# A change to a kernel

A Trainium2 kernel in raw Bass. Each change is traced through the code before it is run; then its result is given, and at the end why.

## The inputs

From the reference program:

~~~python
D_MODEL = 2048
BATCH = 1
SEQ = 256
DEPTH = 1
DEC_BATCH = 8
DEC_SEQ = 8
PAST_LEN = 2048
PAGE_SIZE = 128
NORM_EPS = 1e-6
RWKV_HEAD_DIM = 64
RWKV_WIDTH = D_MODEL // 2
RWKV_HEADS = RWKV_WIDTH // RWKV_HEAD_DIM
W_LORA = 96
A_LORA = 96
G_LORA = 256
RWKV_PROJ = 3 * RWKV_WIDTH + W_LORA + A_LORA + G_LORA
RWKV_GN_EPS = 64e-5
V_DIM = 128
MLA_WIDTH = D_MODEL - RWKV_WIDTH
MLA_HEADS = MLA_WIDTH // V_DIM
Q_LORA = 512
KV_LORA = 256
NOPE_DIM = 128
ROPE_DIM = 64
ROPE_THETA = 10000.0
MLA_SCALE = (NOPE_DIM + ROPE_DIM) ** -0.5
Q_BLOCK = 128
IN_PROJ = RWKV_PROJ + Q_LORA + KV_LORA + ROPE_DIM
MIX_WIDTH = RWKV_WIDTH + MLA_WIDTH
MEM_TOKENS = 256
MEM_HEADS = 4
MEM_HEAD_DIM = 128
MEM_WIDTH = MEM_HEADS * MEM_HEAD_DIM
MEM_SCALE = MEM_HEAD_DIM ** -0.5
N_GROUPS = 4
EXPERTS_PER_GROUP = 8
N_EXPERTS = N_GROUPS * EXPERTS_PER_GROUP
TOP_K = 2
EXPERT_FF = 512
MOE_BLOCK = 128
kernel_name = "hymba_rwkv7_mla_hmoe_step"
F32 = jnp.float32
~~~

The reference program's inputs, by name, type and shape:

~~~text
x_prompt: float32 [1, 256, 2048]
x_sample: float32 [8, 8, 2048]
mem_prompt: float32 [1, 256, 2048]
cache_kv_latent: float32 [1, 160, 128, 256]
cache_k_rope: float32 [1, 160, 128, 64]
cache_mem_k: float32 [1, 8, 256, 4, 128]
cache_mem_v: float32 [1, 8, 256, 4, 128]
state_rwkv: float32 [1, 8, 16, 64, 64]
state_rwkv_shift: float32 [1, 8, 3520]
page_table: int32 [8, 16]
ln_mix_g: float32 [1, 2048]
w_in: float32 [1, 2048, 4352]
rwkv_mu: float32 [1, 3520]
rwkv_w0: float32 [1, 1024]
rwkv_w_w2: float32 [1, 96, 1024]
rwkv_a0: float32 [1, 1024]
rwkv_w_a2: float32 [1, 96, 1024]
rwkv_w_g2: float32 [1, 256, 1024]
rwkv_k_k: float32 [1, 1024]
rwkv_k_a: float32 [1, 1024]
rwkv_r_k: float32 [1, 16, 64]
rwkv_gn_g: float32 [1, 1024]
rwkv_gn_b: float32 [1, 1024]
mla_q_norm_g: float32 [1, 512]
mla_w_qb: float32 [1, 512, 1536]
mla_kv_norm_g: float32 [1, 256]
mla_w_kvb: float32 [1, 256, 2048]
w_out: float32 [1, 2048, 2048]
ln_mem_g: float32 [1, 2048]
mem_norm_g: float32 [1, 2048]
w_mq: float32 [1, 2048, 512]
w_mk: float32 [1, 2048, 512]
w_mv: float32 [1, 2048, 512]
w_mo: float32 [1, 512, 2048]
ln_moe_g: float32 [1, 2048]
w_router_c: float32 [1, 2048, 4]
b_router_c: float32 [1, 4]
w_router_f: float32 [1, 2048, 32]
b_router_f: float32 [1, 32]
w_gate: float32 [1, 32, 2048, 512]
w_up: float32 [1, 32, 2048, 512]
w_down: float32 [1, 32, 512, 2048]
final_norm_g: float32 [2048]
~~~

## The kernel

This version passes the check below. Parts that the changes do not touch are left out, as marked.

~~~python
import math
from contextlib import ExitStack
import concourse.bass as bass
import numpy as np
from concourse import mybir
F32 = mybir.dt.float32
I32 = mybir.dt.int32
ALU = mybir.AluOpType
ACT = mybir.ActivationFunctionType
AX = mybir.AxisListType
D = 2048
DT = D // 128
# ... lines 13 to 113 left out
def load_front(nc, d, S):
    with ExitStack() as ctx:
        sb = lambda n, s, t=F32: ctx.enter_context(nc.sbuf_tensor(n, s, t))
        ps = lambda n, s=(128, 512): ctx.enter_context(nc.psum_tensor(n, list(s), F32))
# ... lines 118 to 267 left out
def project_in(nc, d, S, outs):
    total = len(IN_TILES)
    MIXED = [s for s, (t, _, _) in enumerate(IN_TILES) if t < 28]
    with ExitStack() as ctx:
        sem = lambda n: S.semaphore(nc, "in_" + n)
        sb = lambda n, s, t=F32: ctx.enter_context(nc.sbuf_tensor(n, s, t))
        ps = lambda n: ctx.enter_context(nc.psum_tensor(n, [128, 512], F32))
# ... lines 275 to 534 left out
    both = lambda m, q, e: [((m, q, h), e) for h in range(2)]
# ... lines 536 to 578 left out
        S.arena = sb("rw_arena", [128, sum(w for _, w in names)])
        S.at_X, S.at_solve = at["X"], at["solve"]
# ... lines 581 to 607 left out
        S.nn = flat("X", 0, 4096).rearrange("p (c j n) -> p c j n", c=NCH, j=HP)
        assert at["epos"] == at["cum"] + FULL and HP * 336 >= 2560 and at["tmp"] == at["bb"] + FULL and FULL + 1536 == 4096
        S.y = y = S.al
# ... lines 611 to 616 left out
        bank = [ctx.enter_context(nc.psum_tensor(f"hb{i}", [128, 512], F32)) for i in range(8)]
# ... lines 618 to 1234 left out
def mla_project(nc, d, S, outs):
    with ExitStack() as ctx:
        sb = lambda n, s, t=F32: ctx.enter_context(nc.sbuf_tensor(n, s, t))
        ps = lambda n, s=(128, 512): ctx.enter_context(nc.psum_tensor(n, list(s), F32))
# ... lines 1239 to 1245 left out
        bank = [ps(f"p_proj{i}") for i in range(4)]; p_rot = [ps("p_rot0"), ps("p_rot1")]; p_tok = [ps("p_tok0"), ps("p_tok1")]
# ... lines 1247 to 1440 left out
def mla_prompt(nc, d, S):
    with ExitStack() as ctx:
        sb = lambda n, s, t=F32: ctx.enter_context(nc.sbuf_tensor(n, s, t))
        ps = lambda n, s=(128, 1024): ctx.enter_context(nc.psum_tensor(n, list(s), F32))
        sem = lambda n: S.semaphore(nc, n)
        score = sb("score_p", [128, 2, 4, SEQ]); prob = sb("prob_p", [128, 2, 4, SEQ]); probT = sb("probT_p", [128, 4, 2, 128])
# ... lines 1447 to 1449 left out
        turned = sem("p_turned"); ta = sem("p_turn_a"); made = sem("p_made"); ov = sem("p_out_v")
        GROUPS = [(i, q) for i in range(2) for q in range(2)]
        q_own = sb("q_of_samples", [128, 2, NB * 64]); qp_own = sb("qp_of_samples", [64, NB * 64]); q_apart = sem("q_of_samples_made"); q_spread = sem("q_spread")
        with nc.Block() as block:
# ... lines 1454 to 1467 left out
            def _(pool):
# ... lines 1469 to 1472 left out
                for b in range(NBUF - 1):
                    gather_pages(pool, d, S, b, last_row)
            @block.tensor
            def _(pe):
# ... lines 1477 to 1489 left out
                for g, (i, q) in enumerate(GROUPS):
# ... lines 1491 to 1501 left out
                    for x in range(4):
                        if x % 2 == 0:
                            pe.wait_ge(ta, 2 * g + x // 2 + 1)
                        for ci in range(2):
                            for b in range(i + 1):
                                ins = pe.matmul(p_o[:, 512 * ci + 128 * x:512 * ci + 128 * x + 128], S.c_tok[:, b, 128 * ci:128 * ci + 128], probT[:, x, b, :], start=(b == 0), stop=(b == i))
# ... lines 1508 to 1531 left out
                    for c in parts:
                        if c == 0:
                            dve.wait_ge(S.lat_in[0], 16)
                        if c == 8:
                            dve.wait_ge(S.rope_in[0], 16)
                        turn_key_block(dve, S, 0, c, first_keys(S, c)).then_inc(S.key_turned, 1)
                def keep_out(g):
                    i, q = GROUPS[g]
                    dve.wait_ge(made, g + 1)
                    dve.tensor_copy(S.o_lat[:, :, 4 * q:4 * q + 4, 128 * i:128 * i + 128], p_o[:, :].rearrange("p (c x n) -> p c x n", c=2, x=4)).then_inc(ov, 1)
                largest(0)
                normalize(0)
                for g in range(4):
                    if g == 1:
                        turn_first_keys(range(0, 5))
                    if g == 2:
                        turn_first_keys(range(5, NCB))
                    if g < 3:
                        largest(g + 1)
                        normalize(g + 1)
                    keep_out(g)
            @block.scalar
            def _(act):
                def exponentials(g):
                    w = 128 * (GROUPS[g][0] + 1)
                    act.wait_ge(bias, g + 1)
                    if g >= 2:
                        act.wait_ge(turned, g - 1)
                    for x in range(4):
                        act.activation(prob[:, g % 2, x, 0:w], score[:, g % 2, x, 0:w], ACT.Exp, bias=stat[:, 1, g, x:x + 1], scale=MLA_SCALE,
                                       accum_out=stat[:, 2, g, x:x + 1]).then_inc(exped, 1)
                exponentials(0)
                for g, (i, q) in enumerate(GROUPS):
                    act.wait_ge(turned, g + 1)
                    if g >= 1:
                        act.wait_ge(made, g)
                    for u in range(2):
                        act.copy(probT[:, 2 * u:2 * u + 2, 0:i + 1, :], p_t[:, 512 * u:512 * u + 512].rearrange("p (x b n) -> p x b n", x=2, b=2)[:, :, 0:i + 1, :]).then_inc(ta, 1)
                    if g < 3:
                        exponentials(g + 1)
NBUF = 3
NCB = (KVL + ROPE) // 32
def page_buffers(nc, S, sb):
    S.lat = [sb(f"lat{i}", [128, NPG, KVL]) for i in range(NBUF)]; S.rope = [sb(f"rope{i}", [128, NPG, ROPE]) for i in range(NBUF)]
    S.key_turned = S.semaphore(nc, "k_turned")
    S.lat_in = [S.semaphore(nc, f"lat_in{i}") for i in range(NBUF)]; S.rope_in = [S.semaphore(nc, f"rope_in{i}") for i in range(NBUF)]
def first_keys(S, c):
    home, at = (S.lat[NBUF - 1], 512 * c) if c < 8 else (S.rope[NBUF - 1], 512 * (c - 8))
    return home[:, :, :].rearrange("p k n -> p (k n)")[:, at:at + 512]
def turn_key_block(dve, S, b, c, dst):
    src = S.lat[b % NBUF][:, :, 32 * c:32 * c + 32] if c < 8 else S.rope[b % NBUF][:, :, 32 * (c - 8):32 * (c - 8) + 32]
    return dve.transpose(dst.rearrange("p (k n) -> p k n", n=32), src)
def gather_pages(pool, d, S, b, last_row):
    for cache, dst, signal in ((d['cache_kv_latent'][0], S.lat, S.lat_in), (d['cache_k_rope'][0], S.rope, S.rope_in)):
        pool.indirect_dma_start(out=dst[b % NBUF][:, :, :].rearrange("p k n -> p (k n)"), out_offset=None, in_=cache.rearrange("i (r k) n -> (i r) (k n)", r=8),
                                in_offset=bass.IndirectOffsetOnAxis(ap=S.page_rows[:, b:b + 1], axis=0), bounds_check=last_row, oob_is_err=False).then_inc(signal[b % NBUF], 16)
def mla_sample(nc, d, S):
    with ExitStack() as ctx:
        sb = lambda n, s, t=F32: ctx.enter_context(nc.sbuf_tensor(n, s, t))
        ps = lambda n, s=(128, 512): ctx.enter_context(nc.psum_tensor(n, list(s), F32))
        sem = lambda n: S.semaphore(nc, n)
        lat = S.lat
        kT = sb("k_blocks", [128, NCB, NPG * 32])
        prob = sb("prob_s", [128, 8, 4, 32]); probT = S.probT_s
        new = sb("new_scores", [64, 64]); p_new = sb("p_new", [64, 64]); p_newT = sb("p_newT", [64, 64])
        stat = sb("stat_s", [128, 2, 10]); o_rows = sb("o_rows", [128, KVL])
        qs = sb("q_of_sample", [128, 2, MH, ND]); qps = sb("qp_of_sample", [64, MH, ND]); q_ready = sem("sq_ready")
        score_banks = ps("ps_s", (128, 2048))[:, :].rearrange("p (a n) -> p a n", a=4); p_s, p_n = score_banks[:, :, 0:256], score_banks[0:64, 0, 256:320]
        p_pt = ps("ps_pt", (128, 1024)); p_r = ps("ps_r"); p_o = ps("ps_o")
        key_turned = S.key_turned; key_used = sem("k_used"); scored = sem("s_scored"); chain = sem("s_chain"); bias = sem("s_bias")
        exped = sem("s_exped"); p_turned = sem("s_p_turned"); p_copied = sem("s_p_copied"); new_copied = sem("s_new_copied"); made = sem("s_made"); inverted = sem("s_inverted"); rows = sem("s_rows"); o_turned = sem("s_o_turned"); stored = sem("s_kept")
        with nc.Block() as block:
            @block.sync
            def _(sp):
                sp.wait_ge(scored, NB)
                sp.dma_start(S.raw_out, d['w_out'][0].rearrange("(t p) n -> p t n", p=128)[:, :, 0:128]).then_inc(S.raw_out_in[0], 16)
            @block.gpsimd
            def _(pool):
                last_row = pool.to_reg(NPHYS * 8 - 1)
                for b in range(NBUF - 1, NB):
                    if b < NBUF:
# ... lines 1613 to 1618 stand in the diff
                def past(b, parts):
                    for c in parts:
                        pe.wait_ge(key_turned, NCB * b + c + 1)
                        if c == 0 and b:
                            pe.wait_ge(exped, b)
                        keys = kT[:, c, :] if b else first_keys(S, c)
                        for half in range(2):
                            for a in range(4):
                                quad = slice(32 * a, 32 * a + 32)
                                ins = pe.matmul(p_s[64 * half:64 * half + 64, a, :], S.q_parts[c][quad, 64 * b:64 * b + 64], keys[quad, 256 * half:256 * half + 256], start=(c == 0), stop=(c == NCB - 1))
                        ins.then_inc(key_used, 1)
                def new_keys(b):
                    pe.wait_ge(q_ready, b + 1)
                    for ci in range(2):
                        pe.matmul(p_n, qs[:, ci, :, :].rearrange("p h t -> p (h t)"), S.c[:, ci, SEQ:T], start=(ci == 0), stop=False)
                    pe.matmul(p_n, qps[:, :, :].rearrange("p h t -> p (h t)"), S.kp[:, SEQ:T], start=False, stop=True).then_inc(scored, 1)
                def turn_rows(b):
                    pe.wait_ge(rows, b + 1)
                    if b:
                        pe.wait_ge(stored, b)
                    for ci in range(2):
                        ins = pe.matmul(p_r[:, 64 * ci:64 * ci + 64], o_rows[:, 128 * ci:128 * ci + 128], S.table("eye2"), start=True, stop=True)
                    ins.then_inc(o_turned, 1)
                def turn_probabilities(b):
                    pe.wait_ge(exped, b + 1)
                    if b:
# ... lines 1645 to 1651 stand in the diff
                            ins.then_inc(p_turned, 1)
# ... lines 1653 to 1660 stand in the diff
                        ch = slice(128 * half, 128 * half + 128)
                        ins = pe.matmul(p_o[64 * half:64 * half + 64, ch], p_newT[:, :], S.c_tok[0:64, 2, ch], start=False, stop=True)
                    ins.then_inc(made, 1)
                for b in range(NB):
                    past(b, range(NCB))
                    new_keys(b)
                    if b >= 2:
                        turn_rows(b - 2)
                    if b:
                        turn_probabilities(b - 1)
                        values(b - 1)
                turn_probabilities(NB - 1)
                turn_rows(NB - 2)
                values(NB - 1)
                turn_rows(NB - 1)
            @block.vector
            def _(dve):
                done = [0]
                def step(ins):
                    done[0] += 1
                    ins.then_inc(chain, 1)
                    dve.wait_ge(chain, done[0])
                def turn_keys(b, parts):
                    for c in parts:
                        if c == 0:
                            dve.wait_ge(S.lat_in[b % NBUF], 16 * (b // NBUF + 1))
                        if c == 8:
                            dve.wait_ge(S.rope_in[b % NBUF], 16 * (b // NBUF + 1))
                        if b >= 2:
                            dve.wait_ge(key_used, NCB * (b - 1) + c + 1)
                        turn_key_block(dve, S, b, c, kT[:, c, :]).then_inc(key_turned, 1)
                def largest(b):
                    st = lambda k, half=0: stat[64 * half:64 * half + 64, b % 2, k:k + 1]
                    dve.wait_ge(scored, b + 1)
                    dve.tensor_reduce(stat[:, b % 2, 0:1], p_s, AX.XY, ALU.max)
                    step(dve.tensor_tensor(new[:, :], p_n, S.table("own_causal")[0:64, 64 * b:64 * b + 64], ALU.add))
                    dve.tensor_copy(st(1), st(0, 1))
                    step(dve.tensor_reduce(st(2), new[:, :], AX.X, ALU.max))
                    step(dve.scalar_tensor_tensor(st(3), st(0), st(1), st(2), ALU.max, ALU.max))
                    dve.tensor_scalar(st(4), st(3), -MLA_SCALE, None, ALU.mult)
                    dve.tensor_scalar(st(4, 1), st(3), -MLA_SCALE, None, ALU.mult).then_inc(bias, 1)
                def sums(b):
                    st = lambda k, half=0: stat[64 * half:64 * half + 64, b % 2, k:k + 1]
                    dve.wait_ge(exped, b + 1)
                    step(dve.tensor_copy(st(7), st(5, 1)))
                    step(dve.scalar_tensor_tensor(st(8), st(5), st(7), st(6), ALU.add, ALU.add))
                    step(dve.reciprocal(st(9), st(8)))
                    dve.tensor_copy(st(9, 1), st(9)).then_inc(inverted, 1)
                def store(b):
                    dve.wait_ge(o_turned, b + 1)
                    dve.tensor_copy(S.o_lat[:, :, :, SEQ + ND * b:SEQ + ND * b + ND], p_r[:, 0:128].rearrange("p (c h t) -> p c h t", c=2, h=MH)).then_inc(stored, 1)
                turn_keys(1, range(0, 6))
                largest(0)
                turn_keys(1, range(6, NCB))
                for b in range(1, NB):
                    sums(b - 1)
                    largest(b)
                    if b >= 2:
                        store(b - 2)
                    if b + 1 < NB:
                        turn_keys(b + 1, range(NCB))
                sums(NB - 1)
                store(NB - 2)
                store(NB - 1)
            @block.scalar
            def _(act):
                def queries(b):
                    if b:
                        act.wait_ge(scored, b)
                    act.copy(qs[:, :, :, :].rearrange("p c h t -> p (c h) t"), S.q_lat[:, :, :, SEQ + ND * b:SEQ + ND * b + ND].rearrange("p c h t -> p (c h) t"))
                    act.copy(qps[:, :, :], S.q_pe[:, :, SEQ + ND * b:SEQ + ND * b + ND]).then_inc(q_ready, 1)
                def exponentials(b):
                    act.wait_ge(bias, b + 1)
                    if b:
                        act.wait_ge(p_turned, 3 * b)
                    act.activation(prob[:, :, :, :].rearrange("p j a k -> p a j k"), p_s.rearrange("p a (j k) -> p a j k", k=32), ACT.Exp, bias=stat[:, b % 2, 4:5], scale=MLA_SCALE, accum_out=stat[:, b % 2, 5:6])
                    act.activation(p_new[:, :], new[:, :], ACT.Exp, bias=stat[0:64, b % 2, 4:5], scale=MLA_SCALE, accum_out=stat[0:64, b % 2, 6:7]).then_inc(exped, 1)
# ... lines 1738 to 1746 stand in the diff
                    act.activation(o_rows[:, :], p_o[:, 0:KVL], ACT.Copy, scale=stat[:, b % 2, 9:10]).then_inc(rows, 1)
                queries(0)
                for b in range(NB):
                    if b >= 2:
                        scale_rows(b - 2)
                    if b:
                        copies(b - 1)
                    exponentials(b)
                    if b + 1 < NB:
                        queries(b + 1)
                scale_rows(NB - 2)
                copies(NB - 1)
                scale_rows(NB - 1)
def memory_weights(d, c):
    if c < 8:
        return d[('w_mk', 'w_mv')[c // 4]][0].rearrange("(t p) n -> p t n", p=128)[:, 4 * (c % 4):4 * (c % 4) + 4, :]
    return d['w_mq'][0].rearrange("(t p) n -> p t n", p=128)[:, :, 128 * (c - 8):128 * (c - 8) + 128]
def weight_view(raw, c):
    return raw.rearrange("p (t n) -> p t n", t=4 if c < 8 else DT)
def heads_out(nc, d, S):
    w = d['w_out'][0].rearrange("(t p) n -> p t n", p=128)
    with ExitStack() as ctx:
        sem = lambda n: S.semaphore(nc, "ho_" + n)
        sb = lambda n, s, t=F32: ctx.enter_context(nc.sbuf_tensor("ho_" + n, s, t))
        ps = lambda n: ctx.enter_context(nc.psum_tensor("ho_" + n, [128, 512], F32))
        raw = [S.raw_out] + [sb(f"raw{i}", [128, DT, 128])[:, :, :] for i in range(3)]
        xh, xl = sb("x_high", [128, DT, T], FR), sb("x_low", [128, DT, T], FR)
        wh = [sb(f"w_high{i}", [128, DT, 128], FR) for i in range(2)]; wl = [sb(f"w_low{i}", [128, DT, 128], FR) for i in range(2)]
        p_uv = [ps(f"uv{i}") for i in range(4)]; acc = [ps(f"acc{i}") for i in range(4)]
        uv_made = sem("uv_made"); x_high = sem("x_high"); x_low = sem("x_low"); w_high = sem("w_high"); w_low = sem("w_low"); done = sem("done"); added = sem("added")
        xT_in = sem("xT_in")
        with nc.Block() as block:
            @block.sync
            def _(sp):
                def load(k):
                    sp.dma_start(raw[k % 4], w[:, :, 128 * k:128 * k + 128]).then_inc(S.raw_out_in[k % 4], 16)
                for k in range(1, 4):
                    load(k)
                sp.wait_ge(uv_made, MH)
                sp.dma_start(S.xT[:, :, :].rearrange("p t n -> p (t n)"), S.xT_dram).then_inc(xT_in, 16)
                sp.wait_ge(w_low, 1)
                load(4)
                sp.dma_start(S.mem_tokens, d['mem_prompt'][0].rearrange("(i p) n -> p i n", p=128)).then_inc(S.mem_in, 16)
                sp.dma_start(weight_view(S.spare_late[0], 0), memory_weights(d, 0)).then_inc(S.mem_w_in[0], 16)
                for k in range(5, DT):
                    sp.wait_ge(w_low, k - 3)
                    load(k)
                sp.wait_ge(w_low, 13)
                sp.dma_start(weight_view(S.spare_late[1], 1), memory_weights(d, 1)).then_inc(S.mem_w_in[1], 16)
            @block.tensor
            def _(pe):
                for h in range(MH):
                    if h >= 4:
                        pe.wait_ge(x_low, 8 + h - 3)
                    for ci in range(2):
                        ins = pe.matmul(p_uv[h % 4][:, 0:T], S.w_kvb[:, ci, 256 * h + 128:256 * h + 256], S.o_lat[:, ci, h, :], start=(ci == 0), stop=(ci == 1))
                    ins.then_inc(uv_made, 1)
                for k in range(DT):
                    pe.wait_ge(w_high, k + 1)
                    if k >= 4:
                        pe.wait_ge(added, k - 3)
                    o = acc[k % 4][:, 0:T]
                    for t in range(DT):
                        if k == 0:
                            pe.wait_ge(x_high, t + 1)
                        pe.matmul(o, wh[k % 2][:, t, :], xh[:, t, :], start=(t == 0), stop=False)
                    if k == 0:
                        pe.wait_ge(x_low, DT)
                    for t in range(DT):
                        pe.matmul(o, wh[k % 2][:, t, :], xl[:, t, :], start=False, stop=False)
                    pe.wait_ge(w_low, k + 1)
                    for t in range(DT):
                        ins = pe.matmul(o, wl[k % 2][:, t, :], xh[:, t, :], start=False, stop=(t == DT - 1))
                    ins.then_inc(done, 1)
            @block.scalar
            def _(act):
                def split(k):
                    act.wait_ge(S.raw_out_in[k % 4], 16 * (k // 4 + 1))
                    if k >= 2:
                        act.wait_ge(done, k - 1)
# ... lines 1827 to 1868 left out
        bank = [ctx.enter_context(nc.psum_tensor(f"mi_bank{i}", [128, 512], F32)) for i in range(8)]
# ... lines 1870 to 2050 left out
def memory_attend(nc, d, S):
    with ExitStack() as ctx:
        sb = lambda n, s, t=F32: ctx.enter_context(nc.sbuf_tensor(n, s, t))
        ps = lambda n, s=(128, 1024): ctx.enter_context(nc.psum_tensor(n, list(s), F32))
        sem = lambda n: S.semaphore(nc, n)
        free_low = S.low_row[:, MEMH * MEM + 2 * 512 + MEMH * T:MEMH * MEM + 2 * 512 + MEMH * T + 2 * MEMH * MEM]
        prob = free_low.rearrange("p (i h n) -> p i h n", i=2, h=MEMH); probT = sb("probT_m", [128, MEMH, 2, 128]); stat = sb("stat_m", [128, 4, 2, MEMH])
# ... lines 2058 to 2062 left out
        S.wmo_in = [sem(f"wmo_in{i}") for i in range(4)]
# ... lines 2064 to 2068 left out
        with nc.Block() as block:
# ... lines 2070 to 2083 left out
            def _(pe):
# ... lines 2085 to 2095 left out
                def prompt_out(i):
                    pe.wait_ge(kept, i + 1)
                    for h in range(MEMH):
                        for b in range(2):
                            ins = pe.matmul(p_b[1][:, 512 * i + 128 * h:512 * i + 128 * h + 128], S.mem_v[:, b, 128 * h:128 * h + 128], probT[:, h, b, :], start=(b == 0), stop=(b == 1))
# ... lines 2101 to 2190 left out
            def _(act):
                def keep_turned(i):
# ... lines 2193 to 2195 left out
                    act.copy(probT[:, :, :, :].rearrange("p h b n -> p (h b n)"), p_b[0][:, :]).then_inc(kept, 1)
# ... lines 2197 to 2220 left out
    before = sum(n for _, _, n in S.still_parts[g][:k])
# ... lines 2222 to 2228 left out
def memory_out_and_route(nc, d, S):
    T = S.T
    with ExitStack() as ctx:
        sb = lambda n, s, t=F32: ctx.enter_context(nc.sbuf_tensor(n, s, t))
        ps = lambda n, s=(128, 512): ctx.enter_context(nc.psum_tensor(n, list(s), F32))
# ... lines 2234 to 2250 left out
        before = S.tables_sb[:, TABLE_W - 128:TABLE_W]
# ... lines 2252 to 2490 left out
def experts(nc, d, S, outs, ident):
    with ExitStack() as ctx:
        sb = lambda n, s, t=F32: ctx.enter_context(nc.sbuf_tensor(n, s, t))
        ps = lambda n, s=(128, 512): ctx.enter_context(nc.psum_tensor(n, list(s), F32))
# ... lines 2495 to 2831 left out
        S = Shared()
        S.T = T
        S.x2_dram = nc.dram_tensor("x2_dram", [T, D], F32).ap()
        S.xT_dram = nc.dram_tensor("xT_dram", [128, DT * T], F32).ap()
        S.tables_sb = sb("tables_sb", [128, TABLE_W]); S.vectors = sb("vectors", [128, 256]); S.eps = sb("eps", [128, 1])
        S.ident = S.table("ident")
        S.slot_of = sb("slot_of", [128, 2 * SL]); S.no_row = sb("no_row", [128, 1]); S.row_base = sb("row_base", [128, 1]); S.row_of = sb("row_of", [128, 3, NE, 4])
        S.pos_of = sb("pos_of", [128, 3, NE + 1]); S.most = sb("most", [128, 1], I32); S.shift = sb("shift", [128, 1])
        S.shifted = sem("shifted"); S.w_in = [sem(f"w_in_e{g}") for g in range(6)]
# ... lines 2841 to 2848 left out
        S.qa, S.kv, S.kr, S.k, S.sg, S.st_out = part(128, 4, T), part(128, 2, T), part(64, T), part(128, 8, T), part(128, 2, T), part(128, 512)
        at[0] = 0
        S.mem_kT, S.mem_v, S.mem_q = part(128, MEMH, MEM), part(128, 2, 512), part(128, MEMH, T)
        S.mem_o = S.tables_sb[:, TABLE_AT["centre"][0]:TABLE_AT["centre"][0] + MEMH * T].rearrange("p (h n) -> p h n", h=MEMH)
        S.o_lat = low[:, 0:2 * MH * T].rearrange("p (c h n) -> p c h n", c=2, h=MH)
        S.probT_s = low[:, 2 * MH * T:2 * MH * T + 1024].rearrange("p (j n) -> p j n", j=8)
        S.h3 = low[:, :].rearrange("p (i t q) -> p i t q", i=3, t=DT)
# ... lines 2856 to 2932 left out
~~~

## The check

Each version is built for the chip and then run in the instruction-level simulator with its race detector on. The run must end, and the outputs must be finite and agree with the reference within bounds. A version can fail by a data race, a semaphore race, a deadlock, NaN or inf, wrong values, a read of memory that it has not written, or a refusal by the build. The simulator fills memory that was never written with NaN and refuses most reads of bytes that still belong to an earlier tile. The race detector takes semaphore waits and drains, with what follows from them, as order. Queue order serves between TensorE's matmuls and transposes, except in the row-tile case below; on another engine it does not order a compute instruction's write after an earlier compute instruction's read, whatever the distance. It also counts as data races, when nothing orders them, two engines on one PSUM bank and 32-partition quadrant, reads included; two matmuls from different row tiles of one tiling mode into one bank and quadrant; and two Pool instructions in which different Q7 cores both read or both write the same 16 partitions, the cores being counted from each operand's start partition. A wait on an engine's compute instruction covers its earlier compute instructions. Most reads of SBUF or PSUM bytes last written under another tensor's name are refused, padding included.

## Change 1, to the kernel above

~~~diff
--- before.py
+++ after.py
@@ -1613,6 +1613,7 @@
                         pool.wait_ge(key_used, NCB)
                     else:
                         pool.wait_ge(made, b - NBUF + 1)
+                        pool.wait_ge(new_copied, b - NBUF + 2)
                     gather_pages(pool, d, S, b, last_row)
             @block.tensor
             def _(pe):
@@ -1645,7 +1646,7 @@
                         pe.wait_ge(rows, b)
                     pe.transpose(p_o[0:64, 384:448], p_new[:, :], S.ident[0:64, 0:64]).then_inc(p_turned, 1)
                     if b:
-                        pe.wait_ge(p_copied, 2 * b)
+                        pe.wait_ge(p_copied, 3 * b)
                     for j in range(8):
                         ins = pe.transpose(p_pt[:, 128 * j:128 * j + 128], prob[:, j, :, :].rearrange("p a k -> p (a k)"), S.ident)
                         if j % 4 == 3:
@@ -1653,8 +1654,8 @@
                 def values(b):
                     pe.wait_ge(new_copied, b + 1)
                     for j in range(8):
-                        if j % 4 == 0:
-                            pe.wait_ge(p_copied, 2 * b + j // 4 + 1)
+                        if j in (0, 2, 4):
+                            pe.wait_ge(p_copied, 3 * b + j // 2 + 1)
                         for half in range(2):
                             pe.matmul(p_o[64 * half:64 * half + 64, 0:KVL], probT[:, j, 64 * half:64 * half + 64], lat[b % NBUF][:, 8 * half + j, :], start=(j == 0), stop=False)
                     for half in range(2):
@@ -1738,9 +1739,11 @@
                 def copies(b):
                     act.wait_ge(p_turned, 3 * b + 1)
                     act.copy(p_newT[:, :], p_o[0:64, 384:448]).then_inc(new_copied, 1)
-                    for u in range(2):
-                        act.wait_ge(p_turned, 3 * b + 2 + u)
-                        act.copy(probT[:, 4 * u:4 * u + 4, :].rearrange("p j n -> p (j n)"), p_pt[:, 512 * u:512 * u + 512]).then_inc(p_copied, 1)
+                    act.wait_ge(p_turned, 3 * b + 2)
+                    for j, n in ((0, 2), (2, 2), (4, 4)):
+                        if j == 4:
+                            act.wait_ge(p_turned, 3 * b + 3)
+                        act.copy(probT[:, j:j + n, :].rearrange("p j n -> p (j n)"), p_pt[:, 128 * j:128 * j + 128 * n]).then_inc(p_copied, 1)
                 def scale_rows(b):
                     act.wait_ge(made, b + 1)
                     act.wait_ge(inverted, b + 1)
~~~

### Trace

1. The diff, in order.
- Hunk 1, `gpsimd`: before the gather of sample b ≥ 3, `wait_ge(new_copied, b - NBUF + 2)` is added. It touches `new_copied` and the timing of writes to `S.lat` and `S.rope`.
- Hunk 2, `turn_probabilities(b)`: the wait on `p_copied` goes from 2b to 3b. It guards PSUM `p_pt`.
- Hunk 3, `values(b)`: the waits on `p_copied` move to j = 0, 2, 4, with values 3b + j//2 + 1. They guard reads of `probT`.
- Hunk 4, `copies(b)`: two copies of four blocks become copies of 2, 2 and 4 blocks, each incrementing `p_copied`. The `p_turned` waits move.

2. Hunk 1: can the new wait close a cycle? NB is 8 and NBUF is 3. Gather 2 takes the branch `wait_ge(key_used, NCB)` and has no new wait. Gather 3 waits for `made` 1 and `new_copied` 2; gather 5 for `made` 3 and `new_copied` 4; gather 7 for `made` 5 and `new_copied` 6. `copies(b)` raises `new_copied` to b + 1, so gather g needs `copies(g-2)`.

3. First trip, gather 3 and `copies(1)`. ScalarE runs `copies(1)` in its iteration 2, after `scale_rows(0)`. The copy waits for `p_turned` 4, the first transpose of `turn_probabilities(1)`, which stands in TensorE's iteration 2 after `past(2)`, `new_keys(2)` and `turn_rows(0)`. `past(2)` needs keys of sample 2, turned by VectorE in iteration 1 from gather 2. `scale_rows(0)` needs `made` 1 from TensorE iteration 1 and `inverted` 1 from `sums(0)` in VectorE iteration 1. `turn_rows(0)` needs `rows` 1. VectorE first needs gather 3 in `turn_keys(3)`, at the end of iteration 2. None of these predecessors needs gather 3.

4. Middle trip, VectorE iteration b = 5. Before `turn_keys(6)` it runs `sums(4)`, `largest(5)` and `store(3)`. Gather 6 needs `new_copied` 5, that is `copies(4)` in ScalarE iteration 5, behind `scale_rows(3)`. That needs `made` 4 (TensorE iteration 4) and `inverted` 4 (`sums(3)`, VectorE iteration 4). The TensorE side needs `past(5)`, whose keys VectorE turned in iteration 4; `turn_rows(3)`, which waits for `rows` 4 and `stored` 3 (`store(2)`, VectorE iteration 4); and `exped` 5 from ScalarE iteration 4. All precede `turn_keys(6)`, so the chain does not return to gather 6.

5. Last trip: gather 7 needs `copies(5)` in ScalarE iteration 6. TensorE iteration 6 uses keys of sample 6, and `turn_keys(7)` comes at the end of VectorE iteration 6. The same layout holds, and the highest value asked, 6, is below the final 8. The gather's overwrite is still behind the kept `made` wait: for b = 3, `made` 1 ends `values(0)`, the last reader of `lat[0]`. For later samples TensorE has also waited for `key_turned` of sample b - 3 before that `made`, which covers VectorE's reads. `new_copied` has a single incrementing engine and no printed decrement, so a second waiting engine can be met only by that same series.

6. Hunk 4: are the `p_turned` counts still right? Each `turn_probabilities` gives one increment for the 64-row transpose, one at j = 3 and one at j = 7, so sample b ends at 3b + 3. The first copy waits for 3b + 2, hence blocks 0 to 3 are written. The second, of blocks 2 and 3, has no wait of its own, but stands behind that one in the ScalarE stream and needs nothing newer. The third waits for 3b + 3, hence blocks 4 to 7. For b = 0 the values are 2 and 3; for b = 3, 11 and 12; for b = 7, 23 and 24.

7. Hunk 4: could the second copy meet a TensorE write in its bank? `p_pt` is 1024 fp32 per partition, two 2 KiB banks. Copies at columns 0:256 and 256:512 read the first bank. TensorE may at that time be writing columns 512:1024, the second bank. The Trainium skill's PSUM page makes a collision one of the same bank and quadrant, so these are apart. The next writes to the first bank come in `turn_probabilities(b+1)`, behind hunk 2's wait.

8. Hunk 2: 3b must mean all copies of the samples before b. Three increments per sample give 3 after sample 0, 12 after sample 3 and 21 after sample 6. For b = 1 the wait is 3, for b = 4 it is 12, for b = 7 it is 21. Both banks of `p_pt` are fully read before the transposes overwrite them. It cannot block: `copies(b-1)` needs only `turn_probabilities(b-1)` and ScalarE work already placed ahead, while `values(b-1)` asks for the same 3b.

9. Hunk 3: each block of `probT` against its copy. For b = 0, j = 0 waits for 1 (blocks 0, 1), j = 2 for 2 (blocks 2, 3), j = 4 for 3 (blocks 4 to 7); j = 5, 6, 7 follow in the same stream. For b = 3 the values are 10, 11, 12; for b = 7, 22, 23, 24. The slices written are 0:2, 2:4 and 4:8, which meet without a gap and match source columns 0:256, 256:512 and 512:1024. The element counts per partition are 256, 256 and 512 on both sides.

10. Could `copies(b)` overwrite `probT` while `values(b-1)` reads it? The transposes of sample b follow `values(b-1)` on TensorE for every b, the tail included: `values(6)` is in iteration 7, before `turn_probabilities(7)`. Matmuls complete in program order, as the Trainium skill's TensorE page states, so `p_turned` 3b + 2 covers those reads. Within one sample, TensorE reads blocks 0 and 1 while ScalarE writes 2 and 3: disjoint columns.

11. Other users. `p_copied` is waited for only in the two retimed places in this printed function. `exponentials(b)` waits for `p_turned` 3b, untouched, before rewriting `prob`. ScalarE fp32 reads of PSUM into `probT`, in SBUF, are legal for any of these lengths. `p_o` is still written in `values` only after `new_copied`, and read by `scale_rows` after `made`. No tensor is added.

12. Forecast: the counts agree at three per sample throughout, and the new Pool wait looks backwards only. The riskiest new access is the matmul on `probT` block 2 while finer copies are under way; `pe.wait_ge(p_copied, 3 * b + j // 2 + 1)` closes it with 3b + 2. The riskiest wait, gather 3 on `new_copied` 2, is met from iteration 2 without sample 3. The definition of `S.semaphore` is left out and is not guessed at. A pass is expected.

Verdict before the run: it passes the check (chance of passing: 96 in 100).

### Result

The version passed the check. It also gave the right result on a Trainium2 chip.

## Why change 1 passed

A near version failed with a data race:

~~~text
PsumBankConflict: PSUM bank conflict (core 0): Activation READ(ps_pt) and the earlier PE WRITE(ps_pt) both use PSUM bank 4, partitions 0-31, and nothing orders them: the earlier instruction is PE instruction #4002 and engine Activation is only synchronized with PE instructions through #4000.
Prior Instruction I-6871 :  PE Matmult out=[dt.float32@ps_pt_set+384:[[1024, 128], [1, 128]]] in=[dt.float32@tables_sb_set:[[3712, 128], [1, 128]], dt.float32@prob_s_set+384:[[1024, 128], [1, 128]]] start_tensor_calc=True stop_tensor_calc=True is_transpose=True tile_size=(128, 128) tile_position=(0, 0)  update:S[s_p_turned]++1
[cut]
~~~

From that version to this one (the hunks that bear on the fault; one other is left out):

~~~diff
--- before.py
+++ after.py
@@ -1647,14 +1647,14 @@
                     pe.transpose(p_o[0:64, 384:448], p_new[:, :], S.ident[0:64, 0:64]).then_inc(p_turned, 1)
                     if b:
-                        pe.wait_ge(p_copied, 4 * b)
+                        pe.wait_ge(p_copied, 3 * b)
                     for j in range(8):
                         ins = pe.transpose(p_pt[:, 128 * j:128 * j + 128], prob[:, j, :, :].rearrange("p a k -> p (a k)"), S.ident)
-                        if j % 2 == 1:
+                        if j % 4 == 3:
                             ins.then_inc(p_turned, 1)
                 def values(b):
                     pe.wait_ge(new_copied, b + 1)
                     for j in range(8):
-                        if j % 2 == 0:
-                            pe.wait_ge(p_copied, 4 * b + j // 2 + 1)
+                        if j in (0, 2, 4):
+                            pe.wait_ge(p_copied, 3 * b + j // 2 + 1)
                         for half in range(2):
                             pe.matmul(p_o[64 * half:64 * half + 64, 0:KVL], probT[:, j, 64 * half:64 * half + 64], lat[b % NBUF][:, 8 * half + j, :], start=(j == 0), stop=False)
@@ -1734,13 +1734,15 @@
                     act.wait_ge(bias, b + 1)
                     if b:
-                        act.wait_ge(p_turned, 5 * b)
+                        act.wait_ge(p_turned, 3 * b)
                     act.activation(prob[:, :, :, :].rearrange("p j a k -> p a j k"), p_s.rearrange("p a (j k) -> p a j k", k=32), ACT.Exp, bias=stat[:, b % 2, 4:5], scale=MLA_SCALE, accum_out=stat[:, b % 2, 5:6])
                     act.activation(p_new[:, :], new[:, :], ACT.Exp, bias=stat[0:64, b % 2, 4:5], scale=MLA_SCALE, accum_out=stat[0:64, b % 2, 6:7]).then_inc(exped, 1)
                 def copies(b):
-                    act.wait_ge(p_turned, 5 * b + 1)
+                    act.wait_ge(p_turned, 3 * b + 1)
                     act.copy(p_newT[:, :], p_o[0:64, 384:448]).then_inc(new_copied, 1)
-                    for u in range(4):
-                        act.wait_ge(p_turned, 5 * b + 2 + u)
-                        act.copy(probT[:, 2 * u:2 * u + 2, :].rearrange("p j n -> p (j n)"), p_pt[:, 256 * u:256 * u + 256]).then_inc(p_copied, 1)
+                    act.wait_ge(p_turned, 3 * b + 2)
+                    for j, n in ((0, 2), (2, 2), (4, 4)):
+                        if j == 4:
+                            act.wait_ge(p_turned, 3 * b + 3)
+                        act.copy(probT[:, j:j + n, :].rearrange("p j n -> p (j n)"), p_pt[:, 128 * j:128 * j + 128 * n]).then_inc(p_copied, 1)
                 def scale_rows(b):
                     act.wait_ge(made, b + 1)
~~~

The change could most easily have broken at the finer copies of `p_pt`. A copy of two blocks reads only 256 of the 512 columns in a PSUM bank, so it is tempting to start it once those two blocks are transposed. The bank would then still be receiving the next transposes. Here `if j % 4 == 3:` keeps the increment at the last block of each bank. `act.wait_ge(p_turned, 3 * b + 2)` stands before both two-block copies, and `3 * b + 3` before the four-block one. While the first bank is read, TensorE can write only the second. `pe.wait_ge(p_copied, 3 * b)` holds back the next sample.

The near version incremented at `if j % 2 == 1:` and its copies waited for `5 * b + 2 + u`. Its message names a write at `ps_pt_set+384`, block 3, as PE #4002, with ScalarE ordered only through #4000. That fits block 1, so the reader is likely the copy of blocks 0 and 1. Columns 0 to 255 and 384 to 511 are disjoint but share bank 4.

The deciding rule is the bank-and-quadrant rule, in the message and on the Trainium skill's PSUM page. That page calls the collision a hardware error, so the near version would likely do harm on a chip (not run).

The trace in hindsight. The forecast was right. Step 7 decided it: both two-block copies read the first bank while TensorE can write only the second. Step 6 supplies the counts, 3b + 2 and 3b + 3, and they recount correctly. Steps 8 and 9 give 3, 12 and 21 before reuse of `p_pt`, and 22, 23 and 24 for the last sample, also correct. Steps 2 to 5 rightly find that `new_copied` at b - 1 needs no later gather. Step 12 leaves `S.semaphore` open because its definition is left out; the pass shows no semaphore fault in this version.

To carry over. When a PSUM evacuation is split into copies smaller than a bank, check that each copy waits for the last TensorE write to the whole bank and quadrant that is not itself held back until after the copy, not just for the columns it reads.
